# A change to a kernel

A Trainium2 kernel in raw Bass. Each change is traced through the code before it is run; then its result is given, and at the end why.

## The inputs

From the reference program:

~~~python
D_MODEL = 2048
BATCH = 1
SEQ = 256
DEPTH = 1
MEM_LEN = 256
NORM_EPS = 1e-6
DA_HEADS = 8
DA_QK_DIM = 64
DA_V_DIM = 2 * DA_QK_DIM
DA_WIDTH = DA_HEADS * DA_V_DIM
Q_BLOCK = 128
HG_HEADS = 8
HG_DK = 128
HG_DV = 128
HG_WIDTH = HG_HEADS * HG_DV
HG_CHUNK = 64
MIX_WIDTH = DA_WIDTH + HG_WIDTH
DA_Q_COLS = DA_HEADS * 2 * DA_QK_DIM
DA_K_COLS = DA_HEADS * 2 * DA_QK_DIM
DA_V_COLS = DA_WIDTH
HG_KEY_COLS = HG_HEADS * HG_DK
HG_VAL_COLS = HG_HEADS * HG_DV
IN_SIZES = (DA_Q_COLS, DA_K_COLS, DA_V_COLS, HG_KEY_COLS, HG_KEY_COLS, HG_VAL_COLS, HG_VAL_COLS)
IN_COLS = sum(IN_SIZES)
IN_SPLITS = tuple(int(v) for v in np.cumsum(IN_SIZES)[:-1])
REL_BUCKETS = 32
REL_MAX_DIST = 128
CX_HEADS = 4
CX_HEAD_DIM = 128
CX_WIDTH = CX_HEADS * CX_HEAD_DIM
FFN_HIDDEN = ((8 * D_MODEL // 3 + 255) // 256) * 256
POOL_WINDOWS = (2, 4, 8, 16)
POOL_GROUPS = 4
POOL_WIDTH = D_MODEL // 2
POOL_GROUP_DIM = POOL_WIDTH // POOL_GROUPS
GLA_HEADS = 4
GLA_KEY_DIM = D_MODEL // 2
def setup_inputs(seed=0):
    out = dict(first_inputs(seed))
    for name, value in second_inputs(seed + 1).items():
        if name != "x":
            out[name + "_2"] = value
    return out
def setup_inputs(seed=0):
    import zlib
    import numpy as np
    out = dict(_drawn_inputs(seed))
    spreads = {}
    factors = {'mix_post_g': 2.951,
     'cross_pre_g': 3.73,
     'cross_post_g': 10.401,
     'ffn_pre_g': 3.147,
     'ffn_post_g': 44.586,
     'da_subln_g': 3.522,
     'hg_onorm_g': 5.03,
     'b_gate_2': 11.634,
     'pool_scale_2': 125.068,
     'gla_norm_2': 154.625,
     'b_branch_gates_2': 64.0,
     'norm_ffn_post_2': 25.089,
     'norm_mix_pre_2': 4.238,
     'w_gate_up_2': 3.65,
     'norm_mix_post_2': 21.239}
    for name, (base, spread) in spreads.items():
        noise = np.random.default_rng([zlib.crc32(name.encode()), seed]).standard_normal(out[name].shape)
        drawn = base * np.exp(spread * noise) if base else spread * noise
        out[name] = __import__('jax').numpy.asarray(drawn.astype(out[name].dtype))
    for name, factor in factors.items():
        out[name] = (out[name] * factor).astype(out[name].dtype)
    return out
~~~

## The kernel

This version passes the check below. Parts that the changes do not touch are left out, as marked.

~~~python
from contextlib import ExitStack
import numpy as np
import concourse.bass as bass
from concourse import mybir
F32 = mybir.dt.float32
F32R = mybir.dt.float32r
U8 = mybir.dt.uint8
ACT = mybir.ActivationFunctionType
ALU = mybir.AluOpType
AXX = mybir.AxisListType.X
P = 128
D = 2048
T = 256
# ... lines 14 to 18 left out
GOFF = {n: sum(GCOLS[:i]) for i, n in enumerate(GAINS)}
# ... lines 20 to 31 left out
    dead = np.broadcast_to(np.where(m > 255, -1e30, 0.0).astype(np.float32), (8, 384))
    masks = [i[:, None] == i[None, :]]
    for L in LEVELS:
# ... lines 35 to 50 left out
        need = {}
# ... lines 52 to 61 left out
    def op(self, e, fn, after=(), inc=True):
# ... lines 63 to 67 left out
    def dma(self, e, name, out, in_, after=()):
        if name not in self.sem:
            self.sem[name] = self.ctx.enter_context(self.nc.semaphore("d_" + name))
            self.n[name] = 0
        self.wait(e, after)
        self.n[name] += 16
        self.q[e].append(("dma", lambda g: g.dma_start(out, in_), name))
        return (name, self.n[name])
# ... lines 76 to 85 left out
def build(nc, A, out, scratch):
    ctx = ExitStack()
    with ctx:
        Q = Queues(nc, ctx)
        def sb(name, shape, dt=F32):
# ... lines 91 to 94 left out
        RH = sb("RH", [P, NH, 1024], F32R)
        RL = sb("RL", [P, NH, 1024], F32R)
        AH, AL = sb("AH", [P, 16, T], F32R), sb("AL", [P, 16, T], F32R)
        BH, BL = sb("BH", [P, 16, T], F32R), sb("BL", [P, 16, T], F32R)
        X = sb("X", [P, 2, D])
# ... lines 100 to 102 left out
        MASK = sb("MASK", [P, 8, P], U8)
# ... lines 104 to 106 left out
        RR = sb("RR", [P, 1, T])
        PS = ctx.enter_context(nc.psum_tensor("PS", [P, 8, 512], F32))
        ident, flip = EYE[:, 0:P], EYE[:, P:2 * P]
        def U(k, n=1):
            return AR[:, k * 2048:(k + n) * 2048]
        def gcol(name, c=0):
            return GC[:, GOFF[name] + c:GOFF[name] + c + 1]
# ... lines 114 to 118 left out
        def act(o, i, f=ACT.Copy, scale=1.0, bias=0.0, accum=None, after=()):
            return Q.op("act", lambda g: g.activation(o, i, f, bias=bias, scale=scale, accum_out=accum), after)
        def tt(o, a, b, f, after=(), e="dve"):
            return Q.op(e, lambda g: g.tensor_tensor(o, a, b, f), after)
        def ts(o, a, s1, s2, f0, f1=None, after=(), e="dve"):
# ... lines 124 to 126 left out
        def stt(o, a, s, b, f0, f1, after=()):
            return Q.op("dve", lambda g: g.scalar_tensor_tensor(o, a, s, b, f0, f1), after)
        def red(o, i, f, after=(), negate=False):
            return Q.op("dve", lambda g: g.tensor_reduce(o, i, AXX, f, negate=negate), after)
        def cp(o, i, after=(), e="dve"):
            return Q.op(e, lambda g: g.tensor_copy(o, i), after)
        def mm(o, l, r, start, stop, after=(), inc=False):
            return Q.op("pe", lambda g: g.matmul(o, l, r, start=start, stop=stop, skip_group_check=True), after, inc)
        def tr(o, i, after=(), inc=False):
            return Q.op("pe", lambda g: g.transpose(o, i, ident), after, inc)
        def split(src, h, l, scale=None, after=()):
            if scale is None:
                t = act(h, src, after=after)
                return tt(l, src, h.bitcast(F32), ALU.subtract, [t])
            t = act(h, src, scale=scale, after=after)
            return stt(l, src, scale, h.bitcast(F32), ALU.mult, ALU.subtract, [t])
        def splits(parts, after=()):
# ... lines 144 to 148 left out
        def rsqrt(ss, n, k, after):
            a, b = stat(k), stat(k)
            t = ts(a, ss, 1.0 / n, EPS, ALU.mult, ALU.add, after)
            return b, tt(b, a, NEG[:, 0:k], ALU.pow, [t], "pool")
        free = {b: [] for b in range(8)}
        slots, groups = [], {}
        def group(name, w, k0, nk, c0, nc_=512):
            per = min(nk, 1024 // nc_)
            ids = []
            for k in range(k0, k0 + nk, per):
                src = w[k * P:(k + per) * P, c0:c0 + nc_].rearrange("(k p) n -> p k n", p=P)
                ids.append(len(slots))
# ... lines 161 to 169 stand in the diff
        group("cq", A["w_cq"][0], 0, 16, 0)
        group("ckv1", A["w_ckv"][0], 0, 16, 512)
        for j in range(4):
            group(f"co{j}", A["w_co"][0], 0, 4, 512 * j)
        PARTS = [(0, 4), (4, 8), (8, 11)]
        def ffn_groups(tag, wg, wu, wo):
            for p, (a, b) in enumerate(PARTS):
                for j in range(a, b):
                    group(f"{tag}g{j}", wg, 0, 16, 512 * j)
                    group(f"{tag}u{j}", wu, 0, 16, 512 * j)
# ... lines 180 to 188 stand in the diff
            group(f"P{j}", w_in2, 0, 16, 512 * j)
        for j in range(4):
            group(f"G0{j}", w_in2, 0, 16, 7184 + 512 * j)
        for j in range(4):
            group(f"ya{j}", A["w_branch_a_2"][0], 0, 8, 512 * j)
        for j in range(4):
            group(f"V{j}", w_in2, 0, 16, 3072 + 512 * j)
        for j in range(4):
            group(f"R{j}", w_in2, 0, 16, 5136 + 512 * j)
        for j in range(4):
            group(f"G1{j}", w_in2, 0, 16, 9232 + 512 * j)
# ... lines 200 to 203 left out
        ffn_groups("H", A["w_ffn_gate_2"][0], A["w_ffn_up_2"][0], A["w_ffn_down_2"][0])
        raw_read, lo_done, pe_done = [], [], []
# ... lines 206 to 208 left out
        def ensure(n):
            while len(lo_done) <= min(n, len(slots) - 1):
                i = len(lo_done)
                src, per, w = slots[i]
# ... lines 213 to 221 left out
        sides = []
        def pump():
            for s in list(sides):
                if next(s, "end") == "end":
                    sides.remove(s)
        def side(s):
            sides.append(s)
        def drain(s=None):
            while (s in sides) if s is not None else sides:
                pump()
        def run(name, H, L, feature, banks, after=(), ready=None):
            ids = groups[name]
            last = None
            first = list(after) + [free[b] for b in banks]
            k = 0
            for si in ids:
                ensure(si + LA)
                _, per, w = slots[si]
                h = si % NH
                hi = RH[:, h, 0:per * w].rearrange("p (k n) -> p k n", k=per)
                lo = RL[:, h, 0:per * w].rearrange("p (k n) -> p k n", k=per)
                need = first + [lo_done[si]]
                first = []
                for j in range(per):
                    s0 = k == 0
                    if ready:
                        while ready[k] is None:
# ... lines 249 to 255 stand in the diff
                            mm(o, lo[:, j, cs], H[:, k, :], s0 and c % 2 == 0, False, need)
                            need = []
                            mm(o, hi[:, j, cs], H[:, k, :], False, False)
                            last = mm(o, hi[:, j, cs], L[:, k, :], False, fin, inc=j == per - 1 and c == 3)
                    else:
                        for b in range(2):
                            o = PS[:, banks[b], 0:w]
                            bs = slice(b * P, b * P + P)
                            mm(o, L[:, k, bs], hi[:, j, :], s0, False, need)
                            need = []
                            mm(o, H[:, k, bs], lo[:, j, :], False, False)
                            last = mm(o, H[:, k, bs], hi[:, j, :], False, fin, inc=j == per - 1 and b == 1)
                    k += 1
                    if j == per - 1:
                        pe_done.append(last)
                    if per == 2 or j == per - 1:
                        pump()
            return last
        turn = [0]
        def unit(n=2):
            b = 2 * (turn[0] % n)
            turn[0] += 1
            return [b, b + 1]
        def flat(banks):
            return PS[:, banks[0]:banks[1] + 1, :].rearrange("p b n -> p (b n)")
# ... lines 281 to 285 left out
        MEM = U(4, 2).rearrange("p (b d) -> p b d", b=2)
# ... lines 287 to 290 left out
        def norm_t(src, src_toks, H, L, gain, banks, dst_free=()):
            done = []
# ... lines 293 to 305 left out
        row_ready, row_read, col = [], [], [None]
# ... lines 307 to 337 left out
        def rowed(o, banks, after, k=None):
            src = flat(banks).rearrange("p (c t) -> p c t", t=T)
            o = o.rearrange("p (c t) -> p c t", t=T)
            r = RR[:, 0:1, :].broadcast_to([P, 4, T])
            if k is None:
                t = tt(o, src, r, ALU.mult, list(after) + row_ready)
            else:
                t = stt(o, src, k, r, ALU.mult, ALU.mult, list(after) + row_ready)
            free[banks[0]] = free[banks[1]] = [t]
            row_read.append(t)
            return t
        def coled(o, banks, after):
            for b in range(2):
                t = act(o[:, b, :], PS[:, banks[b], 0:o.shape[2]], scale=col[0][:, b:b + 1], after=list(after) + row_ready)
            free[banks[0]] = free[banks[1]] = [t]
            return t
        def gain_rows(name, after):
            return Q.dma("pool", "gb", U(8), A[name].broadcast_to([P, D]), after)
        GB = U(8).rearrange("p (a n) -> p a n", a=1)
        def post_norm(M, mtoks, ssq):
# ... lines 358 to 360 left out
            res = []
# ... lines 362 to 366 left out
        def token_groups(names, H, L, M, ready, d_gb, m_free, junk):
            ssq = stat(8).rearrange("p (b c) -> p b c", b=2)
            toks, last = [], [[], []]
            for c, n in enumerate(names):
                bk = unit()
                t = run(n, H, L, False, bk, (), ready if c == 0 else None)
                cs = slice(c * 512, c * 512 + 512)
                w = [t] + m_free()
                sq = lambda b, after: act(junk[b], PS[:, bk[b], :], ACT.Square, accum=ssq[:, b, c:c + 1],
                                           after=after + last[b])
                mul = lambda b, after: tt(M[:, b, cs], PS[:, bk[b], :], GB[:, 0, cs], ALU.mult, after)
                t0, v1 = sq(0, w), mul(1, w + [d_gb])
                t1, v0 = sq(1, [v1]), mul(0, [t0])
                last = [[t0], [t1]]
                free[bk[0]], free[bk[1]] = [v0], [t1]
                toks += [t1, v0]
            return ssq, toks
        al = list(range(8))
        xr = norm_t(X, d_x, AH, AL, GOFF["mix_pre_g"], al)
        rg = start_row(X, d_x, SP4, 7)
        mem_ready = []
        def mem_side():
# ... lines 389 to 402 stand in the diff
                for c in range(2):
                    for blk in range(2):
                        cc = 2 * i + c
                        t = tr(PS[:, b, c * T + blk * P:c * T + blk * P + P], MEM[:, blk, cc * P:cc * P + P],
                               sc + [d_eye] + free[b], inc=c == 1 and blk == 1)
                yield
                gm = GOFF["mem_norm_g"] + 2 * i
                t = splits([(PS[:, b, c * T:c * T + T], BH[:, 2 * i + c, :], BL[:, 2 * i + c, :],
                             GC[:, gm + c:gm + c + 1]) for c in range(2)], [t, d_gc])
                free[b] = [t]
                mem_ready.append(t)
        BIAS = U(8).rearrange("p (h n) -> p h n", h=8)
        bias_ready, lam_ready, lb_ready = [], [], []
        neglam, lb, oml = stat(1), stat(8), stat(8)
        def bias_side():
# ... lines 418 to 427 left out
            t2 = tt(x[0], lg, lg, ALU.subtract, [d_gc])
# ... lines 429 to 434 left out
            t2 = act(x[0], x[0], ACT.Exp, after=[t2])
# ... lines 436 to 449 left out
            for c in range(2):
                for b in (6, 7):
                    j = 2 * c + b - 6
                    t = mm(PS[:, b, :], flip, U(3)[:, 512 * j:512 * j + 512], True, True, [d, d_eye] + free[b], inc=True)
                    t = act(U(8)[:, 512 * j:512 * j + 512], PS[:, b, :], after=[t, d_mask])
                    free[b] = [t]
                    ts_.append(t)
                yield
            bias_ready.extend(ts_)
        LAM0 = 0.8 - 0.6 * float(np.exp(0.0))
        bias_g = [bias_side()]
# ... lines 461 to 496 stand in the diff
            qv, kv = hv(U(0)), hv(U(1))
# ... lines 498 to 504 stand in the diff
            t0 = tt(S[:, :, 0:256], PS[:, 4:6, 0:256], Bh.broadcast_to([P, 2, 256]), ALU.add,
                    done + bias_ready + s_free[h % 2])
            t1 = tt(S[:, :, 256:384], PS[:, 4:6, 256:384], Bh[:, :, P:T].broadcast_to([P, 2, P]), ALU.add, done)
            free[4] = free[5] = [t0, t1]
            nm, l, rc = stat(4), stat(4), stat(4)
            t0 = red(nm[:, 0:2], S[:, :, 0:256], ALU.max, [t0], negate=True)
            t1 = red(nm[:, 2:4], S[:, :, 256:384], ALU.max, [t1], negate=True)
            e = []
            for m in range(2):
                for c, cs, t in ((m, slice(0, 256), t0), (2 + m, slice(256, 384), t1)):
                    e.append(act(S[:, m, cs], S[:, m, cs], ACT.Exp, bias=nm[:, c:c + 1], accum=l[:, c:c + 1], after=[t]))
            yield
            yield
            t = Q.op("dve", lambda g: g.reciprocal(rc, l), e)
            t = ts(rc.rearrange("p (a m) -> p a m", m=2)[:, :, 1], rc.rearrange("p (a m) -> p a m", m=2)[:, :, 1],
                   neglam, None, ALU.mult, after=[t] + lam_ready)
            a = []
            for c, cs in ((0, slice(0, 256)), (2, slice(256, 384))):
                t1 = ts(S[:, 1, cs], S[:, 1, cs], rc[:, c + 1:c + 2], None, ALU.mult, after=[t])
# ... lines 524 to 529 stand in the diff
            yield
            t = act(aT, PS[:, 6, 0:384], after=[t] + a_free[h % 2])
# ... lines 532 to 538 stand in the diff
            yield
            t = cp(ODA[:, :, h, :], PS[:, 7, 0:T].rearrange("p (b d) -> p b d", b=2), [t] + bias_ready)
# ... lines 541 to 585 stand in the diff
            def products(lhs, rhs, need):
                pos = 0
                toks = {}
                for u in range(nu):
                    for s in range(2):
                        bk, o = banks[pos // 4], (pos % 4) * P
                        for c in range(kc):
                            t = mm(PS[:, bk, o:o + P], blk(lhs, u, c, s), blk(rhs, u, c, s), pos % 4 == 0 and c == 0,
                                   c == kc - 1, need + free[bk], inc=pos % 4 == 3 and c == kc - 1)
# ... lines 595 to 598 left out
            def pick(toks, mi):
                for n, bk in enumerate(banks):
                    d = dst[:, 512 * n:512 * n + 512].rearrange("p (r t) -> p r t", t=P)
                    m = MASK[:, mi:mi + 1, :].broadcast_to([P, 4, P])
                    src = PS[:, bk, :].rearrange("p (r t) -> p r t", t=P)
# ... lines 604 to 607 left out
            for L in todo:
# ... lines 609 to 617 left out
                bv, ev, qv, kv = w(b), w(E), w(q), w(k)
# ... lines 619 to 622 left out
                if L < 64:
                    t0 = tt(ev[:, :, L:2 * L], bv[:, :, L:2 * L], ref, ALU.subtract, aft)
                elif L == 64:
                    t0 = cp(ev[:, :, L:2 * L], bv[:, :, L:2 * L], aft)
                else:
                    t2 = cp(ev[:, :, P:T], bv[:, :, P:T], aft)
                    t0 = tt(ev[:, :, P + 64:T], ev[:, :, P + 64:T], bv[:, :, P + 63:P + 64].broadcast_to([P, n, 64]),
                            ALU.add, [t2])
                    t1 = tt(ev[:, :, 0:64], ev[:, :, 0:64], bv[:, :, 63:64].broadcast_to([P, n, 64]), ALU.add, [t1])
                t = act(E, E, ACT.Exp, scale=escale, after=[t0, t1])
                yield
# ... lines 634 to 639 stand in the diff
                    yield
                    pick(toks, 1 + LEVELS.index(L))
                    yield
                    continue
                bk = banks[0]
                for u in range(nu):
                    for c in range(kc):
                        t = mm(PS[:, bk, u * P:u * P + P], blk(E, u, c, 0), blk(E, u, c, 1), u == 0 and c == 0,
                               c == kc - 1, [t0, t1] + free[bk], inc=u == nu - 1 and c == kc - 1)
                e_busy = [t]
                yield
                t = cp(cross, PS[:, bk, 0:nu * P], [t] + list(cross_free))
                free[bk] = [t]
# ... lines 653 to 679 stand in the diff
        for j in range(2):
            bk = unit()
            t = run(f"i{j}", AH, AL, False, bk)
            for h in heads:
# ... lines 684 to 700 stand in the diff
                b = 4 + i % 2
                for c in range(2):
                    for blk in range(2):
                        t = tr(PS[:, b, c * T + blk * P:c * T + blk * P + P], o[:, blk, 2 * i + c, :],
                               da_normed + free[b], inc=c == 1 and blk == 1)
                yield
                hl = slice(2 * i, 2 * i + 2)
                t = split(PS[:, b, :].rearrange("p (c t) -> p c t", c=2), AH[:, hl, :], AL[:, hl, :], subg,
# ... lines 709 to 766 stand in the diff
        xr = norm_t(X, xt, AH, AL, GOFF["cross_pre_g"], al, [pe_done[groups["wo3"][-1]]])
        rg = start_row(X, xt, SP4, 7)
        QX, PX, PT = U(7)[:, 0:1024], U(0).rearrange("p (n k) -> p n k", k=T), U(1)
        bk = unit()
        t = run("cq", AH, AL, True, bk, (), xr)
        drain(rg)
        t = rowed(QX, bk, [t] + norm_done, float(P) ** -0.5)
        t_qx, pts = t, []
        def cross():
            yield
            sc, ex = [], []
# ... lines 778 to 808 left out
        bk = unit()
        u = run("ckv1", BH, BL, False, bk)
        tvx = act(VX, PS[:, bk[0]:bk[1] + 1, :], after=[u] + lev_done)
        free[bk[0]] = free[bk[1]] = [tvx]
        drain()
# ... lines 814 to 825 left out
        d_gb = gain_rows("cross_post_g", mt)
        ssq, mt = token_groups([f"co{c}" for c in range(4)], BH, BL, M23, oxr, d_gb, lambda: row_ready, SQ)
        xt = post_norm(M23, mt, ssq)
        AH, AL, BH, BL = BH, BL, AH, AL
        xr = norm_t(X, xt, BH, BL, GOFF["ffn_pre_g"], al, [pe_done[groups["cq"][-1]]])
        rg = start_row(X, xt, SP4, 7)
        def ffn(tag, inH, inL, hidH, hidL, in_ready, post, x_toks, hid_free, rg, old_mt):
# ... lines 833 to 839 left out
            for p, (a, b) in enumerate(PARTS):
                hid = []
                for j in range(a, b):
                    g = unit(4)
                    tg_ = run(f"{tag}g{j}", inH, inL, True, g, (), in_ready if j == 0 else None)
                    drain(rg)
# ... lines 846 to 852 left out
                    hl = slice(4 * (j - a), 4 * (j - a) + 4)
# ... lines 854 to 858 left out
                for c in range(4):
                    bk = unit(4)
                    t = run(f"{tag}o{p}_{c}", hidH, hidL, False, bk, (), hid if c == 0 else None)
                    cs = slice(512 * c, 512 * c + 512)
                    src = PS[:, bk[0]:bk[1] + 1, :]
# ... lines 864 to 869 left out
                    if p == 2:
                        for k in range(2):
                            t = act(SQ[k], Fa[:, k, cs], ACT.Square, accum=ssq[:, k, c:c + 1],
                                    after=[acc[c]] + row_ready + mt[-2:])
                        mt += [t, tt(Fa[:, :, cs], Fa[:, :, cs], GB[:, :, cs].broadcast_to([P, 2, 512]), ALU.mult,
                                     [t, d], "pool" if c < 3 else "dve")]
                hid_free = [pe_done[-1]]
            return post_norm(Fa, mt, ssq), mt
        xt, mt = ffn("F", BH, BL, AH, AL, xr, "ffn_post_g", sum(xt, []), [pe_done[groups["co3"][-1]]], rg, mt)
        xr = norm_t(X, xt, BH, BL, GOFF["norm_mix_pre_2"], al, [pe_done[groups["Fu10"][-1]]])
        rg = start_row(X, xt, SP4, 7)
        old = sum(xt, []) + mt
        WP = U(8).rearrange("p (g k n) -> p g k n", g=4, k=2)
        d_wp = Q.dma("pool", "wp", WP, A["w_pool_2"][0].rearrange("g (k p) n -> p g k n", p=P), mt)
# ... lines 884 to 914 stand in the diff
            yield
            for j in range(2):
                a, m = [], []
                for c in range(4 * j, 4 * j + 4):
                    z = PS[:, 4 + c // 2, (c % 2) * T:(c % 2) * T + T]
                    cs = slice(c * T, c * T + T)
                    m.append(ts(G2[:, cs], z, gcol("b_gate_2", c), 0.0, ALU.add, ALU.min, zt + old))
                for c in range(4 * j, 4 * j + 4):
# ... lines 923 to 931 stand in the diff
                for k in range(2):
                    ks = slice(1024 * j + 512 * k, 1024 * j + 512 * k + 512)
                    g_ready[j].append(Q.op("dve", lambda g, ks=ks: g.tensor_tensor_scan(
                        G2[:, ks], SM[:, :], G2[:, ks], 0.0, ALU.mult, ALU.add), [t]))
                yield
# ... lines 937 to 942 stand in the diff
            tq.append(rowed(U(0)[:, 1024 * j:1024 * j + 1024], bk, [t] + old, 0.0625))
        ATT2 = SP4
        AX2 = SM
        att_zero = []
        def gla_levels(j):
            while gs in sides:
# ... lines 949 to 955 stand in the diff
                              ATT2[:, 512 * j:512 * j + 512], AX2[:, 256 * j:256 * j + 256], 2, 2, [6 + j], 0.0625,
# ... lines 957 to 970 stand in the diff
            src, prev = pv, tp + old + gu_free
            bufs = [s0, s1, s0, s1]
# ... lines 973 to 983 stand in the diff
            end = []
            for g, w in enumerate((2, 4, 8, 16)):
                s, cs = bufs[g], slice(2 * g, 2 * g + 2)
                cnt = early[:, 16 * g:16 * g + 16].unsqueeze(1).broadcast_to([P, 2, 16])
                a = tt(tmp, s[:, cs, 0:16], cnt, ALU.mult, res[g] + prev + end)
                b = stt(s[:, cs, :], s[:, cs, :], 1.0 / w, pv[:, cs, :], ALU.mult, ALU.subtract, [a])
                b = tt(s[:, cs, 0:16], tmp, pv[:, cs, 0:16], ALU.subtract, [b])
# ... lines 991 to 1009 left out
        for j in range(4):
            bk = unit()
            t = run(f"G0{j}", BH, BL, True, bk)
            if j == 2:
                drain(ps_)
# ... lines 1015 to 1025 left out
        for s in lev:
            drain(s)
        V2 = U(0, 2).rearrange("p (b n) -> p b n", b=2)
        tv = []
# ... lines 1030 to 1111 left out
        drain()
# ... lines 1113 to 1123 left out
        d_gb = gain_rows("norm_mix_post_2", ox_ready)
# ... lines 1125 to 1127 left out
        xr = norm_t(X, xt, AH, AL, GOFF["norm_ffn_pre_2"], al, [pe_done[groups["yb3"][-1]]])
        rg = start_row(X, xt, SP4, 7)
# ... lines 1130 to 1136 left out
        Q.wait("sp", ends)
# ... lines 1138 to 1169 left out
    A = {n: nc.dram_tensor("in_" + n, a.shape, mybir.dt.from_np(a.dtype), kind="ExternalInput").ap()
         for n, a in arrays.items()}
# ... lines 1172 to 1176 left out
~~~

## The check

Each version is built for the chip and then run in the instruction-level simulator with its race detector on. The run must end, and the outputs must be finite and agree with the reference within bounds. A version can fail by a data race, a semaphore race, a deadlock, NaN or inf, wrong values, a read of memory that it has not written, or a refusal by the build. The simulator fills memory that was never written with NaN and refuses most reads of bytes that still belong to an earlier tile. The race detector takes semaphore waits and drains, with what follows from them, as order. Queue order serves between TensorE's matmuls and transposes, except in the row-tile case below; on another engine it does not order a compute instruction's write after an earlier compute instruction's read, whatever the distance. It also counts as data races, when nothing orders them, two engines on one PSUM bank and 32-partition quadrant, reads included; two matmuls from different row tiles of one tiling mode into one bank and quadrant; and two Pool instructions in which different Q7 cores both read or both write the same 16 partitions, the cores being counted from each operand's start partition. A wait on an engine's compute instruction covers its earlier compute instructions. Most reads of SBUF or PSUM bytes last written under another tensor's name are refused, padding included.

## Change 1, to the kernel above

~~~diff
--- before.py
+++ after.py
@@ -161,9 +161,9 @@
                 slots.append((src, per, nc_))
             groups[name] = ids
         w_in, w_in2 = A["w_in"][0], A["w_in_2"][0]
-        for n, c in (("q", 0), ("k", 1024), ("v", 2048), ("f", 3072), ("qh", 4096), ("i", 5120), ("g", 6144)):
-            for j in range(2):
-                group(f"{n}{j}", w_in, 0, 16, c + 512 * j)
+        IN = {"q": 0, "k": 1024, "v": 2048, "f": 3072, "qh": 4096, "i": 5120, "g": 6144}
+        for n in ("q0", "k0", "v0", "q1", "k1", "v1", "f0", "qh0", "f1", "qh1", "i0", "i1", "g0", "g1"):
+            group(n, w_in, 0, 16, IN[n[:-1]] + 512 * int(n[-1]))
         group("ckv0", A["w_ckv"][0], 0, 16, 0)
         for j in range(4):
             group(f"wo{j}", A["w_out"][0], 0, 16, 512 * j)
@@ -180,9 +180,9 @@
                 for c in range(4):
                     group(f"{tag}o{p}_{c}", wo, 4 * a, 4 * (b - a), 512 * c)
         ffn_groups("F", A["w_ffn_in"][0][:, 0:FF], A["w_ffn_in"][0][:, FF:2 * FF], A["w_ffn_out"][0])
-        for j in range(2):
-            group(f"K{j}", w_in2, 0, 16, 2048 + 512 * j)
+        group("K0", w_in2, 0, 16, 2048)
         group("LR", w_in2, 0, 16, 5120, 16)
+        group("K1", w_in2, 0, 16, 2048 + 512)
         for j in range(2):
             group(f"Q{j}", w_in2, 0, 16, 1024 + 512 * j)
         for j in range(2):
@@ -249,7 +249,13 @@
                             pump()
                         need = need + [ready[k]]
                     fin = si == ids[-1] and j == per - 1
-                    if feature:
+                    if feature and w < P:
+                        o = PS[0:w, banks[0], 0:T]
+                        mm(o, lo[:, j, :], H[:, k, :], s0, False, need)
+                        need = []
+                        mm(o, hi[:, j, :], H[:, k, :], False, False)
+                        last = mm(o, hi[:, j, :], L[:, k, :], False, fin, inc=j == per - 1)
+                    elif feature:
                         for c in range(4):
                             o = PS[:, banks[c // 2], (c % 2) * T:(c % 2) * T + T]
                             cs = slice(c * P, c * P + P)
@@ -389,14 +395,18 @@
             ss = stat(2)
             for _ in range(4):
                 yield
-            sq = [act(U(6 + b), MEM[:, b, :], ACT.Square, accum=ss[:, b:b + 1], after=[d_mem]) for b in range(2)]
-            yield
+            sq = []
+            for b in range(2):
+                sq.append(act(U(6 + b), MEM[:, b, :], ACT.Square, accum=ss[:, b:b + 1], after=[d_mem]))
+                yield
+                yield
             r, t = rsqrt(ss, D, 2, sq)
             yield
             yield
             sc = []
             for b in range(2):
                 sc.append(act(MEM[:, b, :], MEM[:, b, :], scale=r[:, b:b + 1], after=[t] + sq))
+                yield
                 yield
             for i in range(8):
                 b = 4 + i % 2
@@ -461,36 +471,10 @@
         hv = lambda ap: ap.rearrange("p (h t) -> p h t", t=T)
         tq, tk, tv = [], [], []
         V = U(2).rearrange("p (b n) -> p b n", b=2)
-        for j in range(2):
-            bk = unit()
-            t = run(f"q{j}", AH, AL, True, bk, (), xr if j == 0 else None)
-            drain(rg)
-            if j == 0:
-                d_hot = Q.dma("sp", "hot", U(2)[0:32, 0:384], A["c_hot"])
-                d_dead = Q.dma("sp", "dead", U(2)[0:8, 384:768], A["c_dead"])
-                d_rel = Q.dma("sp", "rel", U(2)[0:32, 768:776], A["rel_bias"])
-                d_lam = Q.dma("sp", "lam", U(2)[:, 776:1032], A["lambdas"].broadcast_to([P, 256]))
-                d_mem = Q.dma("sp", "mem", MEM, A["mem"][0].rearrange("(b p) d -> p b d", p=P))
-                d_mask = Q.dma("sp", "mask", U(8)[:, 0:1024], A["c_mask"])
-                d_mask = cp(MASK[:, :, :].rearrange("p a b -> p (a b)"), U(8)[:, 0:1024], [d_mask])
-                side(bias_g[0])
-                side(mem_side())
-            tq.append(rowed(U(0)[:, 1024 * j:1024 * j + 1024], bk, [t], 0.125))
-        for j in range(2):
-            bk = unit()
-            t = run(f"k{j}", AH, AL, True, bk)
-            tk.append(rowed(U(1)[:, 1024 * j:1024 * j + 1024], bk, [t]))
-        for j in range(2):
-            bk = unit()
-            t = run(f"v{j}", AH, AL, False, bk)
-            for g_ in bias_g:
-                drain(g_)
-            tv.append(coled(V[:, :, 512 * j:512 * j + 512], bk, [t] + lam_ready + bias_ready))
-        drain()
         ODA = U(3).rearrange("p (b h d) -> p b h d", b=2, h=8)
-        s_free, a_free, oda = [list(mem_ready), list(mem_ready)], [list(row_ready), list(row_ready)], []
+        s_free, a_free, oda = [mem_ready, mem_ready], [row_ready, row_ready], []
         def da_head(h):
-            for _ in range(3 * h):
+            for _ in range((5, 4)[h // 4] * (h % 4)):
                 yield
             S = U(7)[:, 1024 * (h % 2):1024 * (h % 2) + 768].rearrange("p (m n) -> p m n", m=2)
             aT = SP4[:, 512 * (h % 2):512 * (h % 2) + 384]
@@ -498,7 +482,7 @@
             done = [None, None]
             for m in range(2):
                 r = slice(64 * m, 64 * m + 64)
-                mm(PS[:, 4 + m, 0:256], qv[r, h, P:T], kv[r, h, :], True, True, tq + tk + free[4 + m])
+                mm(PS[:, 4 + m, 0:256], qv[r, h, P:T], kv[r, h, :], True, True, [tq[h // 4], tk[h // 4]] + free[4 + m])
                 done[m] = mm(PS[:, 4 + m, 256:384], qv[r, h, 0:P], kv[r, h, 0:P], False, True, inc=True)
             yield
             Bh = BIAS[:, h:h + 1, :]
@@ -524,6 +508,7 @@
                 a.append(stt(S[:, 0, cs], S[:, 0, cs], rc[:, c:c + 1], S[:, 1, cs], ALU.mult, ALU.add, [t1]))
             yield
             yield
+            yield
             for c in range(3):
                 t = tr(PS[:, 6, c * P:c * P + P], S[:, 0, c * P:c * P + P], a + free[6], inc=c == 2)
             s_free[h % 2] = [t]
@@ -532,7 +517,7 @@
             free[6] = [t]
             yield
             vs = slice(h * P, h * P + P)
-            mm(PS[:, 7, P:T], aT[:, 0:P], V[:, 0, vs], True, False, [t] + tv + free[7])
+            mm(PS[:, 7, P:T], aT[:, 0:P], V[:, 0, vs], True, False, [t, tv[h // 4]] + free[7])
             mm(PS[:, 7, P:T], aT[:, P:T], V[:, 1, vs], False, True)
             t = mm(PS[:, 7, 0:P], aT[:, T:384], V[:, 0, vs], False, True, inc=True)
             a_free[h % 2] = [t]
@@ -541,45 +526,75 @@
             free[7] = [t]
             oda.append(t)
         heads = [da_head(h) for h in range(8)]
-        for s in heads:
-            side(s)
-        def head_norm(O, n, d, junk, after, junk_free):
-            Of = O.rearrange("p n d -> p (n d)")
-            t = act(junk, Of, ACT.Square, after=list(after) + list(junk_free))
+        def heads_go(half):
+            for h in range(4 * half, 4 * half + 4):
+                side(heads[h])
+        for j in range(2):
+            bk = unit()
+            t = run(f"q{j}", AH, AL, True, bk, (), xr if j == 0 else None)
+            if j == 0:
+                drain(rg)
+                d_hot = Q.dma("sp", "hot", U(2)[0:32, 0:384], A["c_hot"])
+                d_dead = Q.dma("sp", "dead", U(2)[0:8, 384:768], A["c_dead"])
+                d_rel = Q.dma("sp", "rel", U(2)[0:32, 768:776], A["rel_bias"])
+                d_lam = Q.dma("sp", "lam", U(2)[:, 776:1032], A["lambdas"].broadcast_to([P, 256]))
+                d_mem = Q.dma("sp", "mem", MEM, A["mem"][0].rearrange("(b p) d -> p b d", p=P))
+                d_mask = Q.dma("sp", "mask", U(8)[:, 0:1024], A["c_mask"])
+                d_mask = cp(MASK[:, :, :].rearrange("p a b -> p (a b)"), U(8)[:, 0:1024], [d_mask])
+                side(bias_g[0])
+                mg = mem_side()
+                side(mg)
+            tq.append(rowed(U(0)[:, 1024 * j:1024 * j + 1024], bk, [t], 0.125))
+            bk = unit()
+            t = run(f"k{j}", AH, AL, True, bk)
+            tk.append(rowed(U(1)[:, 1024 * j:1024 * j + 1024], bk, [t]))
+            bk = unit()
+            t = run(f"v{j}", AH, AL, False, bk)
+            drain(bias_g[0])
+            tv.append(coled(V[:, :, 512 * j:512 * j + 512], bk, [t] + lam_ready + bias_ready))
+            if j == 0:
+                while mg in sides:
+                    pump()
+                heads_go(0)
+        heads_go(1)
+        def head_norm(O, junk, after):
+            n, d = O.shape[1], O.shape[2]
+            t = act(junk, O.rearrange("p n d -> p (n d)"), ACT.Square, after=after)
             yield
             ss = stat(n)
             t = red(ss, junk.rearrange("p (n d) -> p n d", n=n), ALU.add, [t])
             r, t = rsqrt(ss, d, n, [t])
             yield
             yield
-            norm_done.append(tt(O, O, r.unsqueeze(2).broadcast_to([P, n, d]), ALU.mult, [t]))
+            h = n // 2
+            res = [tt(O[:, c, :], O[:, c, :], r[:, c].unsqueeze(2).broadcast_to([P, h, d]), ALU.mult, [t])
+                   for c in (slice(0, h), slice(h, n))]
+            norm_done.extend(res)
+            return res
         norm_done = []
-        tf, tqh, ti, tg = [], [], [], []
+        tf, tqh, ti, tg = [None, None], [], [], []
         KK, BB, QH, EE = U(4), U(5), U(6), U(7)
-        for j in range(2):
-            bk = unit()
-            t = run(f"f{j}", AH, AL, True, bk)
+        def f_side(j, t):
             cs = slice(1024 * j, 1024 * j + 1024)
-            t = rowed(KK[:, cs], bk, [t] + mem_ready)
             t = act(KK[:, cs], KK[:, cs], ACT.Sigmoid, after=[t])
+            yield
             fs = []
             for h in range(4):
                 hs = slice(1024 * j + T * h, 1024 * j + T * h + T)
                 c = 4 * j + h
                 fs.append(ts(KK[:, hs], KK[:, hs], oml[:, c:c + 1], lb[:, c:c + 1], ALU.mult, ALU.add, [t] + lb_ready))
             t = ts(BB[:, cs], KK[:, cs], 2.0 ** -62, None, ALU.max, after=fs)
+            yield
             t = act(BB[:, cs], BB[:, cs], ACT.Ln, after=[t])
             t2 = ts(KK[:, cs], KK[:, cs], -1.0, 1.0, ALU.mult, ALU.add, fs)
+            yield
+            yield
             sc = []
             for h in range(2):
                 hs = slice(1024 * j + 512 * h, 1024 * j + 512 * h + 512)
                 sc.append(Q.op("dve", lambda g, hs=hs: g.tensor_tensor_scan(BB[:, hs], SM[:, :], BB[:, hs], 0.0,
                                                                             ALU.mult, ALU.add), [t, t_sm]))
-            tf.append([t2] + sc)
-        for j in range(2):
-            bk = unit()
-            t = run(f"qh{j}", AH, AL, True, bk)
-            tqh.append(rowed(QH[:, 1024 * j:1024 * j + 1024], bk, [t] + mem_ready))
+            tf[j] = [t2] + sc
         def levels(todo, q, k, b, E, dst, cross, nu, kc, banks, escale, after, e_free, cross_free, cdone):
             blk = lambda ap, u, c, s: ap[:, (u * kc + c) * T + s * P:(u * kc + c) * T + s * P + P]
             e_busy = list(e_free)
@@ -634,6 +649,7 @@
                 t0 = tt(ev[:, :, L:2 * L], ev[:, :, L:2 * L], qv[:, :, L:2 * L], ALU.mult, [t], "pool")
                 t1 = tt(ev[:, :, 0:L], ev[:, :, 0:L], kv[:, :, 0:L], ALU.mult, [t])
                 yield
+                yield
                 if L < P:
                     toks = products(E, E, [t0, t1])
                     e_busy = list(toks.values())
@@ -653,27 +669,40 @@
                 cdone.append(t)
                 yield
         att, att_x = U(0), SP4
-        lev_done = []
-        att_zero = []
+        lev_done, lev_half, att_zero = [], [[], []], []
         def hg_levels(j, part):
-            while len(oda) < 8 or not norm_done:
+            while len(oda) < 8 or tf[j] is None:
                 yield
             if not att_zero:
                 att_zero.append(Q.op("pool", lambda g: g.memset(att, 0.0), [oda, s_free[0], s_free[1]]))
-            for _ in range(2 * part):
+            for _ in range(3 * part + 1):
                 yield
             cs = slice(1024 * j, 1024 * j + 1024)
+            done = lev_half[j]
             yield from levels(([128, 64, 32, 16], [0, 1, 2, 4, 8])[part], QH[:, cs], KK[:, cs], BB[:, cs],
                               (EE, U(8))[part][:, cs], att[:, cs], att_x[:, 512 * j:512 * j + 512],
-                              4, 1, [4 + 2 * j, 5 + 2 * j], 1.0, tqh + tf[j] + att_zero,
-                              [s_free[0], s_free[1]] + norm_done, [a_free[0], a_free[1]], lev_done)
+                              4, 1, [4 + 2 * j, 5 + 2 * j], 1.0, [tqh[j], tf[j]] + att_zero,
+                              [oda, s_free[0], s_free[1]], [a_free[0], a_free[1]], done)
+            lev_done.extend(done)
+        da_normed = []
         def da_norm():
             while len(oda) < 8:
                 yield
-            yield from head_norm(U(3).rearrange("p (n d) -> p n d", d=P), 16, P, U(8), oda, oda)
-        lev = [hg_levels(j, part) for part in range(2) for j in range(2)]
-        for s in lev:
-            side(s)
+            for c in range(2):
+                da_normed.extend((yield from head_norm(
+                    U(3)[:, 1024 * c:1024 * c + 1024].rearrange("p (n d) -> p n d", d=P),
+                    U(1)[:, 1024 * c:1024 * c + 1024], oda)))
+        lev = [[hg_levels(j, part) for part in range(2)] for j in range(2)]
+        for j in range(2):
+            bk = unit()
+            t = run(f"f{j}", AH, AL, True, bk)
+            t = rowed(KK[:, 1024 * j:1024 * j + 1024], bk, [t] + mem_ready)
+            side(f_side(j, t))
+            bk = unit()
+            t = run(f"qh{j}", AH, AL, True, bk)
+            tqh.append(rowed(QH[:, 1024 * j:1024 * j + 1024], bk, [t] + mem_ready))
+            for s in lev[j]:
+                side(s)
         dn = da_norm()
         side(dn)
         VI = U(2).rearrange("p (b n) -> p b n", b=2)
@@ -684,17 +713,65 @@
                 drain(h)
             ti.append(coled(VI[:, :, 512 * j:512 * j + 512], bk, [t] + oda))
         GT = U(1)
+        mix_ready, a_free_tok = [None] * 16, []
+        hg_end, hg_normed = [], []
+        def hg_out(half):
+            while any(g in sides for g in lev[half]):
+                yield
+            av = att.rearrange("p (h b t) -> p h b t", h=8, b=2)
+            OHG = U(4)[:, 1024 * half:1024 * half + 1024].rearrange("p (b h d) -> p b h d", b=2, h=4)
+            o_t = []
+            for blk in range(2):
+                b = 4 + 2 * half + blk
+                for hh in range(4):
+                    h = 4 * half + hh
+                    o = PS[:, b, hh * P:hh * P + P]
+                    vs = slice(h * P, h * P + P)
+                    t = mm(o, av[:, h, blk, :], VI[:, blk, vs], hh == 0, blk == 0, lev_half[half] + ti + free[b],
+                           inc=hh == 3 and blk == 0)
+                    if blk:
+                        t = mm(o, att_x[:, h * P:h * P + P], VI[:, 0, vs], False, True, inc=hh == 3)
+                hg_end.append(t)
+                yield
+                t2 = cp(OHG[:, blk, :, :], PS[:, b, :].rearrange("p (h d) -> p h d", h=4), [t] + lev_half[half])
+                free[b] = [t2]
+                o_t.append(t2)
+            yield
+            normed = yield from head_norm(
+                U(4)[:, 1024 * half:1024 * half + 1024].rearrange("p (n d) -> p n d", d=P),
+                U(6)[:, 1024 * half:1024 * half + 1024], o_t + lev_half[half])
+            hg_normed.extend(normed)
+            yield
+            while len(tg) < 2 or not a_free_tok:
+                yield
+            if half == 0:
+                yield from da_out()
+            for i in range(2 * half, 2 * half + 2):
+                b = 4 + 2 * half + i % 2
+                for c in range(2):
+                    for blk in range(2):
+                        t = tr(PS[:, b, c * T + blk * P:c * T + blk * P + P], OHG[:, blk, 2 * (i % 2) + c, :],
+                               normed + free[b], inc=c == 1 and blk == 1)
+                yield
+                tmp = U(5)[:, 512 * i:512 * i + 512]
+                t = stt(tmp, PS[:, b, :], gcol("hg_onorm_g"), GT[:, 512 * i:512 * i + 512], ALU.mult, ALU.mult,
+                        [t] + tg + lev_half[half])
+                free[b] = [t]
+                hl = slice(8 + 2 * i, 10 + 2 * i)
+                mix_ready[8 + 2 * i] = mix_ready[9 + 2 * i] = split(
+                    tmp.rearrange("p (c t) -> p c t", c=2), AH[:, hl, :], AL[:, hl, :], None, [t] + a_free_tok)
+        for half in range(2):
+            side(hg_out(half))
         for j in range(2):
             bk = unit()
             t = run(f"g{j}", AH, AL, True, bk)
             gs_ = GT[:, 1024 * j:1024 * j + 1024]
-            tg.append(act(gs_, gs_, ACT.Silu, after=[rowed(gs_, bk, [t] + oda)]))
-        a_free_tok = [pe_done[-1]]
-        drain(dn)
-        da_normed = [norm_done[-1]]
+            if j == 0:
+                drain(dn)
+            tg.append(act(gs_, gs_, ACT.Silu, after=[rowed(gs_, bk, [t] + oda + norm_done)]))
+        a_free_tok.append(pe_done[-1])
         subg = stat(1)
         t_sub = ts(subg, gcol("da_subln_g"), 1.0 - LAM0, None, ALU.mult, after=[d_gc])
-        mix_ready = [None] * 16
         def da_out():
             o = U(3).rearrange("p (b h d) -> p b h d", b=2, h=8)
             for i in range(4):
@@ -709,58 +786,17 @@
                           [t, t_sub] + a_free_tok)
                 free[b] = [t]
                 mix_ready[2 * i] = mix_ready[2 * i + 1] = t
-        OHG = U(4).rearrange("p (b h d) -> p b h d", b=2, h=8)
-        hg_end = []
-        def hg_out():
-            while any(g in sides for g in lev):
-                yield
-            av = att.rearrange("p (h b t) -> p h b t", h=8, b=2)
-            o_t = []
-            for half in range(2):
-                for blk in range(2):
-                    b = 6 + blk
-                    for hh in range(4):
-                        h = 4 * half + hh
-                        o = PS[:, b, hh * P:hh * P + P]
-                        vs = slice(h * P, h * P + P)
-                        t = mm(o, av[:, h, blk, :], VI[:, blk, vs], hh == 0, blk == 0, lev_done + ti + free[b],
-                               inc=hh == 3 and blk == 0)
-                        if blk:
-                            t = mm(o, att_x[:, h * P:h * P + P], VI[:, 0, vs], False, True, inc=hh == 3)
-                    t2 = cp(OHG[:, blk, 4 * half:4 * half + 4, :],
-                            PS[:, b, :].rearrange("p (h d) -> p h d", h=4), [t] + lev_done)
-                    free[b] = [t2]
-                    o_t.append(t2)
-                    hg_end.append(t)
-                yield
-            yield from head_norm(U(4).rearrange("p (n d) -> p n d", d=P), 16, P, U(7), o_t, lev_done)
-            o = OHG
-            yield
-            for i in range(4):
-                b = 6 + i % 2
-                for c in range(2):
-                    for blk in range(2):
-                        t = tr(PS[:, b, c * T + blk * P:c * T + blk * P + P], o[:, blk, 2 * i + c, :],
-                               [norm_done[-1]] + free[b], inc=c == 1 and blk == 1)
-                yield
-                tmp = U(5)[:, 512 * i:512 * i + 512]
-                t = stt(tmp, PS[:, b, :], gcol("hg_onorm_g"), GT[:, 512 * i:512 * i + 512], ALU.mult, ALU.mult,
-                        [t] + tg + lev_done)
-                free[b] = [t]
-                hl = slice(8 + 2 * i, 10 + 2 * i)
-                mix_ready[8 + 2 * i] = mix_ready[9 + 2 * i] = split(
-                    tmp.rearrange("p (c t) -> p c t", c=2), AH[:, hl, :], AL[:, hl, :], None, [t] + a_free_tok)
-        side(da_out())
-        side(hg_out())
         KT, VX = U(6)[:, 0:1024], U(6)[:, 1024:2048].rearrange("p (b n) -> p b n", b=2)
         bk = unit()
         t = run("ckv0", BH, BL, True, bk, mem_ready)
-        for s in lev:
+        for s in lev[0] + lev[1]:
             drain(s)
-        tkx = act(KT, flat(bk), after=[t] + lev_done)
+        while not hg_normed:
+            pump()
+        tkx = act(KT, flat(bk), after=[t] + lev_done + hg_normed)
         free[bk[0]] = free[bk[1]] = [tkx]
         M23 = U(2, 2).rearrange("p (b d) -> p b d", b=2)
-        d_gb = gain_rows("mix_post_g", norm_done + lev_done)
+        d_gb = gain_rows("mix_post_g", lev_done)
         SQ = [SP4[:, 0:512], SP4[:, 512:1024]]
         ssq, mt = token_groups([f"wo{c}" for c in range(4)], AH, AL, M23, mix_ready, d_gb, lambda: hg_end + mix_ready, SQ)
         xt = post_norm(M23, mt, ssq)
@@ -884,31 +920,26 @@
         GU = U(6)[0:16, 0:1024]
         d_gu = Q.dma("pool", "gu", GU, A["w_gate_up_2"][0], old)
         tk, tq = [], []
-        for j in range(2):
-            bk = unit()
-            t = run(f"K{j}", BH, BL, True, bk, (), xr if j == 0 else None)
+        def k_group(j, ready):
+            bk = unit()
+            t = run(f"K{j}", BH, BL, True, bk, (), ready)
             drain(rg)
             tk.append(rowed(U(1)[:, 1024 * j:1024 * j + 1024], bk, [t] + old))
+        k_group(0, xr)
         bk = unit()
-        t = run("LR", BH, BL, False, bk)
-        GL = U(5)[:, 0:32 + T]
-        glr = GL[:, 0:32].rearrange("p (b n) -> p b n", b=2)
-        t = coled(glr, bk, [t] + old)
+        t = run("LR", BH, BL, True, bk)
+        GL = U(5)[0:16, 0:T]
+        t_glr = tt(GL, PS[0:16, bk[0], 0:T], RR[0:16, 0, :], ALU.mult, [t] + old + row_ready)
+        free[bk[0]] = [t_glr]
+        row_read.append(t_glr)
         G2 = U(2)
         g_ready = [[], []]
-        t_glr = t
         def gate_side():
-            yield
-            for blk in range(2):
-                t = tr(PS[0:16, 4, blk * P:blk * P + P], glr[:, blk, :], [t_glr] + free[4], inc=blk == 1)
-            yield
-            t = cp(GL[0:16, 32:32 + T], PS[0:16, 4, 0:T], [t])
-            free[4] = [t]
             yield
             zt = []
             for c in range(8):
-                u = mm(PS[:, 4 + c // 2, (c % 2) * T:(c % 2) * T + T], GU[:, c * P:c * P + P], GL[0:16, 32:32 + T],
-                       c % 2 == 0, True, [t, d_gu] + free[4 + c // 2], inc=c % 2 == 1)
+                u = mm(PS[:, 4 + c // 2, (c % 2) * T:(c % 2) * T + T], GU[:, c * P:c * P + P], GL,
+                       c % 2 == 0, True, [t_glr, d_gu] + free[4 + c // 2], inc=c % 2 == 1)
                 if c % 2:
                     zt.append(u)
             gu_free.append(u)
@@ -923,9 +954,12 @@
                     z = PS[:, 4 + c // 2, (c % 2) * T:(c % 2) * T + T]
                     a.append(act(U(4)[:, c * T:c * T + T], z, ACT.Abs, bias=gcol("b_gate_2", c), after=m + old))
                     free[4 + c // 2] = [a[-1]]
+                yield
                 hs = slice(1024 * j, 1024 * j + 1024)
                 t = act(U(4)[:, hs], U(4)[:, hs], ACT.Exp, scale=-1.0, after=a)
+                yield
                 t = act(U(4)[:, hs], U(4)[:, hs], ACT.Ln, bias=1.0, after=[t])
+                yield
                 yield
                 t = tt(G2[:, hs], G2[:, hs], U(4)[:, hs], ALU.subtract, [t] + m)
                 u4_free.append(t)
@@ -937,6 +971,7 @@
         u4_free, gu_free, lev_done = [], [], []
         gs = gate_side()
         side(gs)
+        k_group(1, None)
         for j in range(2):
             bk = unit()
             t = run(f"Q{j}", BH, BL, True, bk)
@@ -949,7 +984,7 @@
                 yield
             if not att_zero:
                 att_zero.append(Q.op("pool", lambda g: g.memset(ATT2, 0.0), old + row_ready))
-            for _ in range(2 * j):
+            for _ in range(3 * j):
                 yield
             cs = slice(1024 * j, 1024 * j + 1024)
             yield from levels([0, 1, 2, 4, 8, 16, 32, 64, 128], U(0)[:, cs], U(1)[:, cs], G2[:, cs], U(3)[:, cs],
@@ -957,14 +992,14 @@
                               tq + tk + g_ready[j] + att_zero, old, g_ready, lev_done)
         PP, S0, S1 = U(4), U(5), U(7)
         tp = []
+        lev = [gla_levels(0), gla_levels(1)]
+        for s in lev:
+            side(s)
         for j in range(2):
             bk = unit()
             t = run(f"P{j}", BH, BL, True, bk)
             drain(gs)
             tp.append(rowed(PP[:, 1024 * j:1024 * j + 1024], bk, [t] + u4_free))
-        lev = [gla_levels(0), gla_levels(1)]
-        for s in lev:
-            side(s)
         pool_ready, pool_end = [], []
         def pool_side():
             pv, s0, s1 = hv(PP), hv(S0), hv(S1)
@@ -973,11 +1008,14 @@
             res = []
             for g, w in enumerate((2, 4, 8, 16)):
                 sh, c0, dst = w // 2, 2 * g, bufs[g]
-                a = tt(dst[:, c0:8, sh:T], src[:, c0:8, sh:T], src[:, c0:8, 0:T - sh], ALU.add, prev)
-                b = cp(dst[:, c0:8, 0:sh], src[:, c0:8, 0:sh], prev)
-                src, prev = dst, [a, b]
-                res.append([a, b])
-                yield
+                done = []
+                for c in range(c0, 8, 2):
+                    cs = slice(c, c + 2)
+                    done.append(tt(dst[:, cs, sh:T], src[:, cs, sh:T], src[:, cs, 0:T - sh], ALU.add, prev, "pool"))
+                    done.append(cp(dst[:, cs, 0:sh], src[:, cs, 0:sh], prev))
+                    yield
+                src, prev = dst, done
+                res.append(done)
             tmp = stat(32).rearrange("p (c t) -> p c t", c=2)
             early = EYE[:, 256:320]
             wt = []
~~~

### Trace

**Step 1, the hunks.**
- Group order: weight slots become q0,k0,v0,q1,k1,v1,f0,qh0,f1,qh1,i0,i1,g0,g1; K0,LR,K1.
- `run`: a branch for `w < P` writes `PS[0:16, bank, 0:256]`.
- `mem_side`: more yields.
- q/k/v loop: moved below the heads, interleaved; heads start in halves; `da_head` gets a third yield and per-half waits.
- `head_norm`: returns tokens, two multiplies; `f_side` becomes a generator.
- `levels`: one more yield; `hg_levels` per half, offset 3; `lev_half`.
- `da_norm`: junk moves from U(8) to U(1); `hg_out(half)` with banks 4,5 or 6,7 and junk U(6).
- `tkx`, `d_gb`: different waits.
- Second layer: `k_group`, LR as features into U(5)[0:16,0:256], no transpose in `gate_side`; `gla_levels` starts earlier; `pool_side` adds move to Pool.

**Step 2, slot order.** Slots are consumed in creation order. The runs now go q0,k0,v0,q1,k1,v1, then f0,qh0,f1,qh1, i, g, ckv0, and later K0,LR,K1,Q0. Both lists agree.

**Step 3, LR.** `per = min(16, 1024//16) = 16`, so one slot. k=0 issues `lo·H` with start, then `hi·H` and `hi·L`; k=15 ends with stop and `inc=j == per - 1`, so `t` is the last matmul. Lengths match: 16 stationary columns give 16 partitions and 256 columns, half a bank. Start clears quadrant 0 of that bank, which the Trainium skill's PSUM page gives as the zero region; later full-width groups start with their own clear. `t_glr` multiplies by `RR[0:16,0,:]`, the same per-token row that `rowed` uses, after `row_ready`, filled because `k_group(0, xr)` drains `rg`. Only `free[bk[0]]` is renewed; LR never touched the other bank. `row_read` gets the token. GL (16×256) feeds matmuls with `t_glr, d_gu`; it is written before being read.

**Step 4, heads in halves.** Could head 0 use data not produced? It needs `tq[0]`, `tk[0]`, `tv[0]`: all appended before `heads_go(0)`. Heads 0–3 use U(0) and U(1) columns 0:1024 and V columns 0:512 per block, precisely the j=0 writes. q1, k1, v1 write the other halves. `drain(bias_g[0])` precedes `coled`, protecting U(2), and `while mg in sides` precedes the heads, so the live list `mem_ready` is full when `s_free` is read for U(7).

**Step 5, head stagger.** Stages: scores 0, softmax 1, scaling 3, transposes 6, `aT` copy 7, value matmul 8, output copy 9. Head h+2 is 10 pumps later in half 0 and 8 in half 1; it writes S at 11 or 9, after `s_free` is set at 6. Banks 4,5 are held 0–1, bank 6 6–7, bank 7 8–9; neighbours are 5 or 4 apart. Half 0 needs about 24 pumps, and q1,k1,v1 give 48, so head 4 meets no unfinished head.

**Step 6, `f_side`.** `tf[j]` is assigned last; `hg_levels` tests `tf[j] is None`. KK is rowed after `mem_ready`, BB follows it by `fs`. The `t2` write of KK waits for `fs`, as did the removed straight-line text, while the BB clamp reads KK earlier on VectorE. Whether that write is ordered after the read depends on `Q.op`, whose body is left out; waits and relative order here are unaltered, so this hunk adds no exposure.

**Step 7, two level parts on one bank pair.** Do parts 0 and 1 of a half clash? For L>0 the printed yields now give products at stage 3, pick at 4, cycle 5; before, 2, 3 and 4. The relative offset went from 2 to 3. Part 0's first hold moves from [2,3] to [3,4], and part 1's L=0 products from 2+p to 3+p: the relation is unchanged. For later levels, with c yields for L=0 (its lines are left out), the phase is 2+c modulo 4 before and 3+c modulo 5 now. Either is zero for c=2 and minus one for c=1; c=3 or 4 is clear in both. The extra yield and larger offset cancel.

**Step 8, buffers of hg levels.** EE is U(7) and part 1 uses U(8). `norm_done` left `e_free`; its purpose was the junk in U(8), now in U(1). BIAS reads are covered by `oda`, S reads by `s_free`. The U(1) junk is written after `oda`, whose value matmuls follow all score matmuls on TensorE. GT's `rowed` waits for `oda + norm_done` after `drain(dn)`, so the square's reader is finished.

**Step 9, `hg_out`.** Half 0 uses banks 4,5 after `lev[0]` ends; `lev[1]` stays on 6,7. OHG, junk and tmp use columns 1024·half of U(4), U(6), U(5), all of the same half as KK, QH, BB; `lev_half[half]` follows their readers through the products. `da_out` is nested in half 0, so banks 4,5 have one user; the generator holds until `tg` has two and `a_free_tok` is filled, and no pump occurs before `da_out` is defined. Slots of AH are written after `a_free_tok`.

**Step 10, KT.** `while not hg_normed` is satisfied by either half. Only half 0's junk overlaps U(6)[0:1024]. `lev[0]` starts two runs (32 pumps) sooner, and `hg_out(0)` precedes `hg_out(1)` in `sides`, so half 0 fills it first. Half 1's junk overlaps VX, written after a ckv1 matmul that follows wo matmuls waiting on `mix_ready`; ordered. `d_gb` needs only U(8): `lev_done` after the drain covers both part-1 generators. The junk SP4 in `token_groups` waits for `hg_end + mix_ready`.

**Step 11, late-bound names.** `lev`, `lev_done`, `tq`, `att_zero` and AH are rebound later. `hg_out` has no yield after its last `mix_ready`, so it ends no later than the wo0 run.

**Step 12, second layer sides.** `gla_levels` waits for `gs` to leave, so banks 6,7 and `g_ready` are settled; `tq` and `tk` are complete at side(). P writes U(4) after `drain(gs)` and `u4_free`. Pool adds: w=2 writes s0 channels 0–8, w=4 s1 2–8, w=8 s0 4–8, w=16 s1 6–8; each waits for the whole previous `done`, including readers of the overwritten buffer. The VectorE copy writes 0:sh, the Pool add sh:T, disjoint. All Pool operands are SBUF, start at partition 0, and so share the core map. S0 over GL waits for `gu_free`.

**Step 13, weighing.** No printed line yields a certain fault. The riskiest access is KT over half 0's junk, closed by `while not hg_normed` with the 32-pump lead, followed by the level stagger of step 7, resting partly on unseen L=0 yields. The forecast is that the version passes.

Verdict before the run: it passes the check (chance of passing: 79 in 100).

### Result

The version passed the check.

## Why change 1 passed

A near version failed with a data race:

~~~text
PsumBankConflict: PSUM bank conflict (core 0): DVE READ(PS) and the earlier PE WRITE(PS) both use PSUM bank 6, partitions 0-31, and nothing orders them: the earlier instruction is PE instruction #2227 and engine DVE is only synchronized with PE instructions through #2223.
Prior Instruction I-11337 :  PE Matmult out=[dt.float32@PS_set+3456:[[4096, 128], [1, 128]]] in=[dt.float32@AR_set+4992:[[18432, 128], [1, 128]], dt.float32@AR_set+1792:[[18432, 128], [1, 128]]] start_tensor_calc=False stop_tensor_calc=True tile_size=(128, 128) tile_position=(0, 0)  update:S[s_pe]++1
[cut]
~~~

From that version to this one (the hunks that bear on the fault; 3 others are left out):

~~~diff
--- before.py
+++ after.py
@@ -719,5 +723,5 @@
             o_t = []
             for blk in range(2):
-                b = 6 + blk
+                b = 4 + 2 * half + blk
                 for hh in range(4):
                     h = 4 * half + hh
@@ -734,14 +738,15 @@
                 o_t.append(t2)
             yield
-            n0 = len(norm_done)
-            yield from head_norm(U(4)[:, 1024 * half:1024 * half + 1024].rearrange("p (n d) -> p n d", d=P),
-                                 U(6)[:, 1024 * half:1024 * half + 1024], o_t + lev_half[half])
-            normed = norm_done[n0:]
+            normed = yield from head_norm(
+                U(4)[:, 1024 * half:1024 * half + 1024].rearrange("p (n d) -> p n d", d=P),
+                U(6)[:, 1024 * half:1024 * half + 1024], o_t + lev_half[half])
             hg_normed.extend(normed)
             yield
             while len(tg) < 2 or not a_free_tok:
                 yield
+            if half == 0:
+                yield from da_out()
             for i in range(2 * half, 2 * half + 2):
-                b = 6 + i % 2
+                b = 4 + 2 * half + i % 2
                 for c in range(2):
                     for blk in range(2):
@@ -784,5 +787,4 @@
                 free[b] = [t]
                 mix_ready[2 * i] = mix_ready[2 * i + 1] = t
-        side(da_out())
         KT, VX = U(6)[:, 0:1024], U(6)[:, 1024:2048].rearrange("p (b n) -> p b n", b=2)
         bk = unit()
~~~

The easiest break was PSUM sharing among `hg_out(0)`, `hg_out(1)`, `da_out` and the level generators, which interleave at each `yield`. In this version `b = 4 + 2 * half + blk` and `b = 4 + 2 * half + i % 2` give half 0 banks 4 and 5, and half 1 banks 6 and 7. Each half takes over only its own levels' banks, after `while any(g in sides for g in lev[half])`. `yield from da_out()` puts the other user of banks 4 and 5 in sequence inside half 0.

The near version had `b = 6 + blk` and `b = 6 + i % 2` for both halves. The message's write decodes to bank 6, offset 384 (3456 = 6·512 + 384). Its operands are U(2)+896 and U(0)+1792: `VI` and `av` for h=7, blk 0. So it is half 1's last blk-0 matmul, #2227. VectorE was ordered only through #2223, four short, which fits half 1's four blk-0 matmuls. The reader is likely half 0's `stt` or `cp`, resumed after a `yield`. It waits for its own PE token, and `free[6]` is replaced only after its read is queued, so half 1 saw a stale free list.

The deciding rule, in the check and the message, is that two engines on one bank and quadrant need an order; the Trainium skill's PSUM page agrees.

The trace in hindsight. The forecast was right. Step 9 decided it: "Half 0 uses banks 4,5 after `lev[0]` ends; `lev[1]` stays on 6,7", with `da_out` nested. The recounts hold: 16 pumps per 512-column run of 16 k-tiles, a 32-pump lead for `lev[0]`, heads at 5 or 4 pumps, and level cycle 4 before, 5 now.

Step 13 ranked KT over half 0's junk as the riskiest access, whereas the near run failed on the banks that step 9 had closed. Steps 6 and 7 rested on left-out lines (`Q.op`, the L=0 yields). The pass shows only that the check reported nothing on either; the chip was not run.

To carry over. When one generator is split into several that interleave at yields, list the PSUM banks each holds across a yield and check that no other live generator takes the same bank before its reader is queued and its free token renewed.
